# A change to a kernel

A Trainium2 kernel in Tile. Each change is traced through the code before it is run; then its result is given, and at the end why.

## The inputs

From the reference program:

~~~python
D_MODEL = 2048
BATCH = 1
SEQ = 256
DEPTH = 1
CHUNK = 64
N_META = 16
EPS = 1e-5
ALPHA = (2 * DEPTH) ** 0.25
BETA = (8 * DEPTH) ** -0.25
MIX_WIDTH = D_MODEL
MIX_A = MIX_WIDTH // 2
MIX_B = MIX_WIDTH - MIX_A
A_HEAD_DIM = 128
A_HEADS = MIX_A // A_HEAD_DIM
A_KV_RANK = 256
IDX_HEADS = 16
IDX_DIM = 64
TOPK_MAX = 256
Q_BLOCK = 128
REL_BUCKETS = 32
REL_MAX_DIST = 128
G_HEADS = 4
G_VAL_DIM = MIX_B // G_HEADS
G_KEY_DIM = G_VAL_DIM // 2
G_GATE_RANK = 16
G_GATE_NORM = 16.0
P_HEADS = 8
P_NKEYS = 128
P_NEXPERTS = P_NKEYS * P_NKEYS
P_QDIM = 256
P_TOPK = 16
P_BLOCK = 256
SPLITS = (A_HEADS * A_HEAD_DIM,
          A_KV_RANK,
          IDX_HEADS * IDX_DIM,
          IDX_DIM,
          IDX_HEADS,
          G_HEADS * G_KEY_DIM,
          G_HEADS * G_KEY_DIM,
          G_HEADS * G_VAL_DIM,
          G_GATE_RANK,
          G_HEADS * G_VAL_DIM)
IN_COLS = sum(SPLITS)
kernel_name = 'hybrid_dsa_gla_peer_stream_encoder'
_drawn_inputs = setup_inputs
def setup_inputs(seed: int = 0) -> dict:
    key = jax.random.key(seed)
    ks = jax.random.split(key, 20)
    f32 = jnp.float32
    def nrm(k, shape, scale):
        return jax.random.normal(k, shape, f32) * scale
    return {
        'x': nrm(ks[0], (BATCH, SEQ, D_MODEL), 1.0),
        'meta_tokens': nrm(ks[1], (N_META, D_MODEL), 1.0),
        'ln0_g': 1.0 + nrm(ks[2], (D_MODEL,), 0.02),
        'ln0_b': nrm(ks[3], (D_MODEL,), 0.02),
        'rel_bias': nrm(ks[4], (REL_BUCKETS, A_HEADS), 0.5),
        'w_in': nrm(ks[5], (DEPTH, D_MODEL, IN_COLS), D_MODEL ** -0.5),
        'w_uk': nrm(ks[6], (DEPTH, A_HEADS, A_KV_RANK, A_HEAD_DIM), A_HEAD_DIM ** -0.5),
        'w_uv': nrm(ks[7], (DEPTH, A_HEADS, A_KV_RANK, A_HEAD_DIM), A_KV_RANK ** -0.5),
        'w_gk2': nrm(ks[8], (DEPTH, G_GATE_RANK, G_HEADS * G_KEY_DIM), G_GATE_RANK ** -0.5),
        'b_gk': nrm(ks[9], (DEPTH, G_HEADS * G_KEY_DIM), 0.1),
        'gla_norm_g': 1.0 + nrm(ks[10], (DEPTH, G_VAL_DIM), 0.02),
        'w_out': nrm(ks[11], (DEPTH, MIX_WIDTH, D_MODEL), BETA * MIX_WIDTH ** -0.5),
        'ln1_g': 1.0 + nrm(ks[12], (DEPTH, D_MODEL), 0.02),
        'ln1_b': nrm(ks[13], (DEPTH, D_MODEL), 0.02),
        'w_pq': nrm(ks[14], (DEPTH, D_MODEL, P_HEADS * P_QDIM), D_MODEL ** -0.5),
        'sub_keys': nrm(ks[15], (DEPTH, P_HEADS, 2, P_NKEYS, P_QDIM // 2), (P_QDIM // 2) ** -0.5),
        'u_tab': nrm(ks[16], (DEPTH, P_NEXPERTS, D_MODEL), D_MODEL ** -0.5),
        'v_tab': nrm(ks[17], (DEPTH, P_NEXPERTS, D_MODEL), BETA * P_HEADS ** -0.5),
        'ln2_g': 1.0 + nrm(ks[18], (DEPTH, D_MODEL), 0.02),
        'ln2_b': nrm(ks[19], (DEPTH, D_MODEL), 0.02),
    }
def setup_inputs(seed=0):
    import zlib
    import numpy as np
    out = dict(_drawn_inputs(seed))
    spreads = {}
    factors = {'b_gk': 4.405, 'gla_norm_g': 19.332, 'ln2_g': 22.971, 'ln2_b': 23.523, 'rel_bias': 4.792}
    for name, (base, spread) in spreads.items():
        noise = np.random.default_rng([zlib.crc32(name.encode()), seed]).standard_normal(out[name].shape)
        drawn = base * np.exp(spread * noise) if base else spread * noise
        out[name] = __import__('jax').numpy.asarray(drawn.astype(out[name].dtype))
    for name, factor in factors.items():
        out[name] = (out[name] * factor).astype(out[name].dtype)
    return out
~~~

## The kernel

This version passes the check below. Parts that the changes do not touch are left out, as marked.

~~~python
from collections import deque
from contextlib import ExitStack
import numpy as np
import concourse.bass as bass
import concourse.tile as tile
from concourse import mybir
from concourse._compat import with_exitstack
F32 = mybir.dt.float32
F32R = mybir.dt.float32r
F16 = mybir.dt.float16
BF16 = mybir.dt.bfloat16
U8 = mybir.dt.uint8
U32 = mybir.dt.uint32
AF = mybir.ActivationFunctionType
ALU = mybir.AluOpType
AX = mybir.AxisListType
P = 128
D = 2048
KT = 16
NM = 16
S = 256
L = NM + S
EPS = 1e-5
ALPHA = 2.0 ** 0.25
NEG = -3.0e38
TOPK = 64
# ... lines 27 to 39 stand in the diff
    sm = ctx.enter_context(tc.tile_pool(name="sm", bufs=2))
    psp = ctx.enter_context(tc.tile_pool(name="psp", bufs=8, space=bass.MemoryType.PSUM))
    dram = ctx.enter_context(tc.tile_pool(name="dram", bufs=1, space=bass.MemoryType.DRAM))
    def psum():
        return psp.tile([P, 512], F32, name="ps")
    def tmp():
        return sm.tile([P, L], F32, name="tmp", bufs=8)
    queue = deque()
    active = []
    wait = [0]
    def add(gen, gap=1, alone=False):
        queue.append((gen, gap, alone))
    def step():
        for u in list(active):
            try:
                next(u)
            except StopIteration:
                active.remove(u)
        wait[0] -= 1
        if queue and wait[0] <= 0 and (not queue[0][2] or not active):
            u, gap, _ = queue.popleft()
            wait[0] = gap
            try:
                next(u)
                active.append(u)
            except StopIteration:
                pass
    def drain():
        while queue or active:
            step()
    pool_part = [0]
    def load(src):
        raw = st.tile([P, D], F32, name="raw", bufs=2)
# ... lines 73 to 76 left out
    def split(raw, pin=False):
        order = tc.keep_in_program_order if pin else lambda ins: ins
        wh = st.tile([P, D], F32R, name="wh", bufs=2)
        wl = st.tile([P, D], F32R, name="wl", bufs=2)
        cut = D - pool_part[0]
        H = D // 2
        nc.scalar.copy(out=wh[:, :H], in_=raw[:, :H])
        order(nc.vector.tensor_tensor(out=wl[:, :H], in0=raw[:, :H], in1=wh[:, :H].bitcast(F32), op=ALU.subtract))
        def rest():
            nc.scalar.copy(out=wh[:, H:], in_=raw[:, H:])
            if cut > H:
                order(nc.vector.tensor_tensor(out=wl[:, H:cut], in0=raw[:, H:cut], in1=wh[:, H:cut].bitcast(F32), op=ALU.subtract))
            if cut < D:
                nc.gpsimd.tensor_tensor(out=wl[:, cut:], in0=raw[:, cut:], in1=wh[:, cut:].bitcast(F32), op=ALU.subtract)
        rests.append(rest)
# ... lines 92 to 99 left out
    def run(tiles, after=()):
        srcs = [t[0] for t in tiles] + list(after)
        for i, (src, use) in enumerate(tiles):
            w = ahead.pop() if ahead else load_split(src)
            while rests:
                rests.pop()()
            if i + 1 < len(srcs):
                ahead.append(load_split(srcs[i + 1]))
            use(*w)
# ... lines 109 to 112 left out
    def project(wh, wl, hT, lo, hi):
        ps = psum()[:, :hi - lo]
        for kt in range(KT):
            ks = slice(kt * P, (kt + 1) * P)
            mm3(ps, wh[:, ks], wl[:, ks], hT[:, kt, 0, lo:hi], hT[:, kt, 1, lo:hi], kt == 0, kt == KT - 1)
# ... lines 118 to 120 left out
    def project_wide(wh, wl, hT):
        ps = psum()
        for kt in range(KT):
            wk, rk = wh[:, kt * P:(kt + 1) * P], wl[:, kt * P:(kt + 1) * P]
            if kt:
                nc.tensor.matmul(ps[:, :S], rk, hT[:, kt, 0, :S], start=False, stop=False)
            nc.tensor.matmul(ps.rearrange("p (x t) -> p x t", x=2), wk, hT[:, kt, :, :S], start=kt == 0, stop=kt == KT - 1)
            if kt == 0:
                nc.tensor.matmul(ps[:, :S], rk, hT[:, kt, 0, :S], start=False, stop=False)
            if kt % 4 == 3 and kt < KT - 1:
                tick(kt // 4)
        low, out = tmp(), tmp()
        nc.scalar.copy(out=low[:, :S], in_=ps[:, S:])
        nc.vector.tensor_tensor(out=out[:, :S], in0=ps[:, :S], in1=low[:, :S], op=ALU.add)
        return out[:, :S]
    ident = const.tile([P, P], F32, name="ident")
    lnp = const.tile([P, 4, KT], F32, name="lnp")
    nc.sync.dma_start(out=ident, in_=a["c_ident"])
# ... lines 139 to 142 left out
    def rsqrt_steps(out, v, scale):
        n, m = out.shape
        w = sm.tile([P, 3, 8], F32, name="rsq")
        vv, r, t = w[:n, 0, :m], w[:n, 1, :m], w[:n, 2, :m]
        nc.vector.tensor_scalar(out=vv, in0=v, scalar1=scale, scalar2=EPS, op0=ALU.mult, op1=ALU.add)
        nc.vector.tensor_scalar(out=t.bitcast(U32), in0=vv.bitcast(U32), scalar1=1, scalar2=None, op0=ALU.logical_shift_right)
        nc.vector.tensor_scalar(out=r.bitcast(U32), in0=t.bitcast(U32), scalar1=-1.0, scalar2=float(0x5F3759DF), op0=ALU.mult, op1=ALU.add)
        for it in range(3):
            if m == 1:
                nc.vector.scalar_tensor_tensor(out=t, in0=r, scalar=vv, in1=r, op0=ALU.mult, op1=ALU.mult)
            else:
                nc.vector.tensor_tensor(out=t, in0=vv, in1=r, op=ALU.mult)
                nc.vector.tensor_tensor(out=t, in0=t, in1=r, op=ALU.mult)
            nc.vector.tensor_scalar(out=t, in0=t, scalar1=-0.5, scalar2=1.5, op0=ALU.mult, op1=ALU.add)
# ... lines 157 to 174 left out
    mem = g.tile([P, 24576], F32, name="mem")
# ... lines 176 to 191 left out
    iqT, ckvT, aqT, yB = take(8, S), take(2, L), take(8, S), take(8, S)
    yA = aqT
    o = aqT.rearrange("p (t h) v -> p t h v", t=2)
    gkT, vG, gqT, b, kd = take(GW), take(3, 1024), take(4, S), take(GW), take(3, 512)
    AT = [take(4, P) for t in range(2)]
    rst = take(GW // 2).bitcast(BF16)
    wu2 = mem[:, off[0] - 9376:off[0] - 9376 + 2 * D]
    wu = [mem[:, off[0] - 9376 + D * i:off[0] - 9376 + D * (i + 1)] for i in range(2)]
# ... lines 200 to 207 left out
    xm, junk = arena[:NM, 4096:6144], mem[:NM, 12800:14848]
    xs = [arena[:, t * D:(t + 1) * D] for t in range(2)]
    xT = mem[:, 8000:8000 + KT * L].rearrange("p (k t) -> p k t", k=KT)
# ... lines 211 to 213 left out
    mvs = const.tile([P, 2, 3], F32, name="mvs")
    nc.gpsimd.memset(mvs, 1.0)
    part = sm.tile([P, 4], F32, name="part")
    nc.scalar.activation(out=junk, in_=xm, func=AF.Identity, accum_out=part[:NM, 0:1])
    nc.scalar.mul(out=part[:NM, 1:2], in_=part[:NM, 0:1], mul=-1.0 / D)
    nc.scalar.mul(out=mvs[:NM, 0, 2:3], in_=part[:NM, 0:1], mul=1.0 / D)
    nc.scalar.activation(out=junk, in_=xm, func=AF.Square, bias=part[:NM, 1:2], accum_out=part[:NM, 2:3])
    nc.scalar.mul(out=mvs[:NM, 1, 2:3], in_=part[:NM, 2:3], mul=1.0 / D)
    for t in range(2):
        stt = sm.tile([P, 4, 6], F32, name="bnst")
# ... lines 224 to 229 left out
    pss = [psum(), psum()]
    def spread(x):
        for i, (lo, n) in enumerate(((NM, P), (NM + P, P), (0, NM))):
            col = arena[:, 6144 + P * (2 * i + x):6144 + P * (2 * i + x + 1)]
            nc.scalar.copy(out=col[:n], in_=mvs[:n, x, i:i + 1].broadcast_to([n, P]))
            nc.tensor.matmul(pss[x][:, lo:lo + n], col[:n], ident[:n, :n], start=True, stop=True)
    spread(0)
    mean = tmp()
# ... lines 238 to 240 left out
    ahead.append(split(w0, True))
    hT = g.tile([P, KT, 2, L], F32R, name="actT")
    for kt in range(KT):
        if kt == 6:
            rests.pop()()
        xk, full = xT[:, kt], tmp()
        (nc.vector if kt % 4 == 0 else nc.gpsimd).tensor_tensor(out=xk, in0=xk, in1=mean, op=ALU.subtract)
        nc.vector.tensor_tensor(out=xk, in0=xk, in1=pss[1][:, :L], op=ALU.mult)
        nc.scalar.activation(out=full, in_=xk, func=AF.Identity, scale=lnp[:, 0, kt:kt + 1], bias=lnp[:, 1, kt:kt + 1])
# ... lines 250 to 253 left out
        nc.vector.tensor_tensor(out=hT[:, kt, 1], in0=full, in1=hT[:, kt, 0].bitcast(F32), op=ALU.subtract)
# ... lines 255 to 259 left out
    negI = const.tile([P, P], BF16, name="negI")
    flip = const.tile([P, P], F32, name="flip")
    wgk = const.tile([80, 512], F32, name="wgk")
    glp = const.tile([P, 6], F32, name="glp")
    lev = const.tile([P, 7, P], U8, name="lev")
    levf = mem[:, 11264:12160]
    nc.gpsimd.dma_start(out=wgk[64:80], in_=a["w_gk2"])
    nc.gpsimd.dma_start(out=glp, in_=a["gla_p"])
    bvd = dram.tile([8, 400], F32, name="bvd")
    def parameters():
        rb = yB[:32, 0, :8]
        nc.gpsimd.dma_start(out=rb, in_=a["rel_bias"])
        oneh = yB.rearrange("p h s -> p (h s)")[:32, 256:656]
        nc.gpsimd.dma_start(out=oneh, in_=a["c_bucket"])
        nc.gpsimd.dma_start(out=flip, in_=a["c_flip"])
        nc.gpsimd.dma_start(out=levf, in_=a["c_lev"])
        yield
        yield
        yield
        nc.scalar.mul(out=negI, in_=ident, mul=-1.0e30)
        ps = psum()
        nc.tensor.matmul(ps[:8, :400], rb, oneh, start=True, stop=True)
        yield
        bv = yB.rearrange("p h s -> p (h s)")[:8, 768:1168]
# ... lines 284 to 289 stand in the diff
        nc.vector.tensor_copy(out=ikT[:64], in_=ps[:64])
        nc.gpsimd.dma_start(out=ikT[64:], in_=ikT[:64])
        step()
    def index_weights():
        ps = psum()
        for t in range(2):
            nc.tensor.transpose(out=ps[:, t * 16:(t + 1) * 16], in_=misc[96:112, NM + t * P:NM + (t + 1) * P], identity=ident[96:112, 96:112])
        yield
        nc.vector.tensor_copy(out=iw, in_=ps[:, :32].rearrange("p (t i) -> p t i", t=2))
    def use_gk(h):
        def f(wh, wl):
            ps = project(wh, wl, hT, 0, L)
            m, x = gview(gkT)
            nc.scalar.copy(out=m[:, h], in_=ps[:, :NM])
            nc.scalar.copy(out=x[:, h], in_=ps[:, NM:])
            step()
        return f
    def use_gv(j):
        def f(wh, wl):
            ps = project(wh, wl, hT, 0, L)
            gvT = tmp()
            nc.scalar.copy(out=gvT, in_=ps)
            active.append(turn(j, gvT))
            step()
        return f
    def turn(j, gvT):
        yield
        ps = psum()
        for i, (k0, k1) in enumerate(KTILES):
            nc.tensor.transpose(out=ps[:k1 - k0, i * P:(i + 1) * P], in_=gvT[:, k0:k1], identity=ident)
# ... lines 320 to 322 left out
    def use_copy(dst, lo, scale=1.0):
        def f(wh, wl):
            nc.scalar.mul(out=dst, in_=project(wh, wl, hT, lo, L), mul=scale)
            step()
        return f
    def use_aq(h):
        def f(wh, wl):
            nc.scalar.mul(out=aqT[:, h], in_=project(wh, wl, hT, NM, L), mul=128.0 ** -0.5)
            for t in range(2):
                add(attend(h, t), 2)
            step()
        return f
    def use_go(j):
        def f(wh, wl):
            ps = project(wh, wl, hT, NM, L)
            sl = tmp()
            nc.scalar.activation(out=sl[:, :S], in_=ps, func=AF.Silu)
            nc.vector.tensor_tensor(out=yB[:, j], in0=yB[:, j], in1=sl[:, :S], op=ALU.mult)
            step()
        return f
    el = const.tile([P, 16], F32, name="el")
    def gates():
# ... lines 345 to 347 left out
        for h in range(4):
            ps = psum()
            nc.tensor.matmul(ps[:, :L], wgk[64:80, h * P:(h + 1) * P], misc[64:80], start=True, stop=True)
            pss.append(ps)
        yield
        for h, ps in enumerate(pss):
# ... lines 354 to 358 left out
        nc.scalar.activation(out=e1, in_=e1, func=AF.Exp, scale=-1.0)
        yield
        nc.scalar.activation(out=e1, in_=e1, func=AF.Ln, bias=1.0)
        yield
        yield
        nc.vector.scalar_tensor_tensor(out=zb, in0=zb, scalar=0.0, in1=e1, op0=ALU.min, op1=ALU.subtract)
        nc.vector.tensor_tensor_scan(out=b, data0=rst, data1=zb, initial=0.0, op0=ALU.mult, op1=ALU.add)
        yield
        e2 = ws[2]
        for lo, n, w in ((0, 4, NM), (XM, 16, 64)):
            v = cview(b[:, lo:lo + n * w], w)
            nc.vector.tensor_tensor(out=cview(e2[:, lo:lo + n * w], w), in0=v, in1=v[:, :, w - 1:w].broadcast_to([P, n, w]), op=ALU.subtract)
        yield
        nc.scalar.activation(out=e2, in_=e2, func=AF.Exp, scale=-1.0 / 16)
        nc.scalar.activation(out=el, in_=cview(bx, 64)[:, :, 63:64].rearrange("p c m -> p (c m)"), func=AF.Exp, scale=1.0 / 16)
    def decayed_keys():
        e2 = ws[2]
        nc.vector.tensor_tensor(out=e2, in0=e2, in1=gkT, op=ALU.mult)
# ... lines 377 to 379 left out
        for i in range(3):
            ps = psum()
            n = NM if i == 0 else P
            for h in range(4):
                src = e2m[:, h] if i == 0 else e2x[:, h, (i - 1) * P:i * P]
                nc.tensor.transpose(out=ps[:n, h * P:(h + 1) * P], in_=src, identity=ident)
            pss.append(ps[:n])
        yield
        for i, ps in enumerate(pss):
# ... lines 389 to 413 left out
        for t, ps in enumerate(pss):
# ... lines 415 to 423 left out
    def chunk(c):
# ... lines 425 to 435 left out
        for h, ps in enumerate(pss):
# ... lines 437 to 441 left out
        rows = slice(64 * (c % 2), 64 * (c % 2) + 64)
# ... lines 443 to 474 left out
        for hf, ps in enumerate(pss):
# ... lines 476 to 490 left out
        for h, ps in zip(hs, pss):
            nc.scalar.copy(out=band[:, h], in_=ps[:, :L])
    def keys(hs):
        pss = []
        for h in hs:
# ... lines 496 to 498 left out
            pss.append(ps)
        yield
        for h, ps in zip(hs, pss):
            nc.scalar.copy(out=kT[:, h], in_=ps[:, :L])
    def values(i):
        k0, k1 = KTILES[i]
        pss = []
        for c in range(2):
            ps = psum()
            for r in range(2):
                nc.tensor.matmul(ps[:k1 - k0], ckvT[:, r, k0:k1], wu[1][:, r * 1024 + c * 512:r * 1024 + (c + 1) * 512], start=r == 0, stop=r == 1)
            pss.append(ps)
        yield
        for c, ps in enumerate(pss):
            nc.scalar.copy(out=vA[:k1 - k0, i, c * 512:(c + 1) * 512], in_=ps[:k1 - k0])
    score = [sm.tile([P, L], F32, name="acc") for _ in range(2)]
    work = [sm.tile([P, L], F32, name="work") for _ in range(2)]
    nsel = [sm.tile([P, L], BF16, name="nsel") for _ in range(2)]
    def index_heads(t, hds):
# ... lines 518 to 520 left out
        for hd in hds:
            hs = slice(64 * (hd % 2), 64 * (hd % 2) + 64)
            ps = psum()
            nc.tensor.matmul(ps[:, :nk], iqT[hs, hd // 2, t * P:(t + 1) * P], ikT[hs, :nk], start=True, stop=True)
            pss.append(ps)
        yield
        rls = []
        for ps in pss:
            rl = tmp()
            nc.scalar.activation(out=rl[:, :nk], in_=ps[:, :nk], func=AF.Relu, scale=1.0 / 32.0)
            rls.append(rl)
        yield
        for hd, rl in zip(hds, rls):
            if hd == 0:
                nc.vector.tensor_scalar(out=acc[:, :nk], in0=rl[:, :nk], scalar1=iw[:, t, 0:1], scalar2=None, op0=ALU.mult)
            else:
                nc.vector.scalar_tensor_tensor(out=acc[:, :nk], in0=rl[:, :nk], scalar=iw[:, t, hd:hd + 1], in1=acc[:, :nk], op0=ALU.mult, op1=ALU.add)
    def choose(t):
# ... lines 539 to 541 left out
        for i in range(TOPK // 8):
            m8 = sm.tile([P, 8], F32, name="m8")
# ... lines 544 to 548 left out
        nc.vector.tensor_tensor(out=nsel[t][:, :nk], in0=wk[:, :nk], in1=acc[:, :nk], op=ALU.is_equal)
    def attend(h, t):
        nk = KTILES[t + 1][1]
        qs = slice(t * P, (t + 1) * P)
        ps = psum()
# ... lines 554 to 556 left out
        lg = tmp()
        mx = sm.tile([P, 4], F32, name="mx", bufs=4)
        nc.vector.tensor_tensor_reduce(out=lg[:, :nk], in0=ps[:, :nk], in1=band[:, h, L - nk:], scale=1.0, scalar=NEG,
                                       op0=ALU.add, op1=ALU.max, accum_out=mx[:, 0:1])
        nc.vector.tensor_scalar(out=mx[:, 1:2], in0=mx[:, 0:1], scalar1=-1.0, scalar2=None, op0=ALU.mult)
        yield
        nc.scalar.activation(out=lg[:, :nk], in_=lg[:, :nk], func=AF.Exp, bias=mx[:, 1:2], accum_out=mx[:, 2:3])
        yield
        nc.vector.reciprocal(out=mx[:, 3:4], in_=mx[:, 2:3])
        nc.vector.tensor_scalar(out=lg[:, :nk], in0=lg[:, :nk], scalar1=mx[:, 3:4], scalar2=None, op0=ALU.mult)
        yield
        pst = psum()
        for i in range(t + 2):
            k0, k1 = KTILES[i]
            nc.tensor.transpose(out=pst[:k1 - k0, i * P:(i + 1) * P], in_=lg[:, k0:k1], identity=ident)
        yield
        pT = sm.tile([P, 3, P], F32, name="pT")
# ... lines 574 to 576 left out
        ps = psum()
# ... lines 578 to 581 left out
        nc.vector.tensor_copy(out=yA[:, h, qs], in_=ps[:, :P])
    xr = wu2.rearrange("p (t d) -> p t d", t=2)
    def affine(dst, i, row):
        nc.gpsimd.dma_start(out=row, in_=a["ln_rows"][i:i + 1, :].broadcast_to([P, D]))
        for t in range(2):
            nc.gpsimd.tensor_tensor(out=dst[:, t], in0=dst[:, t], in1=row, op=ALU.mult if i % 2 == 0 else ALU.add)
    def residual():
        nc.gpsimd.dma_start(out=xr, in_=a["x"].rearrange("(t p) d -> p t d", p=P))
        for t in range(2):
            nc.vector.tensor_scalar(out=xr[:, t], in0=xr[:, t], scalar1=mvs[:, 0, t:t + 1], scalar2=mvs[:, 1, t:t + 1], op0=ALU.subtract, op1=ALU.mult)
        affine(xr, 0, mem[:, 18784:20832])
        affine(xr, 1, mem[:, 20832:22880])
    w_out = [a["w_out"][c, q] for c in range(4) for q in range(4)]
    run([(w_in[0], use_misc)], [w_in[1]])
    add(gates())
    add(index_weights())
    add(parameters())
    run([(w_in[1 + h], use_gk(h)) for h in range(4)], [w_in[5]])
    add(decayed_keys(), 3)
    run([(w_in[5 + h], use_copy(gqT[:, h], NM, 128.0 ** -0.5)) for h in range(4)], [w_in[9]])
    for li, s_ in ((6, 0), (0, 32), (1, 16), (2, 8), (3, 4), (4, 2), (5, 1)):
        add(level(li, s_), 4)
    run([(w_in[9 + j], use_gv(j)) for j in range(8)], [w_in[17]])
    add(queries_decayed(), alone=True)
    for c in range(4):
        add(chunk(c), alone=True)
    add(out_norm(), alone=True)
    for h in range(4):
        add(out_transposed(h), alone=h == 0)
    add(load_bands(), alone=True)
    run([(w_in[17 + j], use_copy(iqT[:, j], NM)) for j in range(8)], [w_in[25]])
    run([(w_in[25 + j], use_copy(ckvT[:, j], 0)) for j in range(2)], [w_in[27]])
    for t in range(2):
# ... lines 615 to 617 left out
        add(choose(t), alone=True)
    for i in range(3):
        add(values(i))
    run([(w_in[27 + j], use_go(j)) for j in range(8)], [w_in[35]])
    drain()
    residual()
    run([(w_in[35 + j], use_aq(j)) for j in range(8)], [w_out[2]])
    yT = g.tile([P, KT, 2, L], F32R, name="actT")
    def split_y(src, k0):
        for i in range(4):
            ks, js = slice(k0 + 2 * i, k0 + 2 * i + 2), slice(2 * i, 2 * i + 2)
            nc.scalar.copy(out=yT[:, ks, 0, :S], in_=src[:, js])
            nc.vector.tensor_tensor(out=yT[:, ks, 1, :S], in0=src[:, js], in1=yT[:, ks, 0, :S].bitcast(F32), op=ALU.subtract)
    pm = {}
    st1 = [sm.tile([P, 4, 6], F32, name="bnst") for _ in range(2)]
    QS = (2, 3, 0, 1)
    def use_out(c, q):
        first, last = q == QS[0], q == QS[3]
        def f(wh, wl):
            if first:
                pm[c] = [psum(), psum()]
                if c == 0:
                    split_y(yB, 8)
            if q == QS[2] and c == 0:
                drain()
                split_y(yA, 0)
            for t, k in [(t, k) for t in range(2) for k in range(4)]:
                ts_, ks = slice(t * P, (t + 1) * P), slice(k * 512, (k + 1) * 512)
                kt = 4 * q + k
                nc.tensor.matmul(pm[c][t], yT[:, kt, 0, ts_], wh[:, ks], start=first and k == 0, stop=False)
                nc.tensor.matmul(pm[c][t], yT[:, kt, 0, ts_], wl[:, ks], start=False, stop=False)
                nc.tensor.matmul(pm[c][t], yT[:, kt, 1, ts_], wh[:, ks], start=False, stop=last and k == 3)
                if k % 2:
                    tick(2 * t + k // 2)
                if last and k == 3:
                    cs = slice(c * 512, (c + 1) * 512)
                    nc.vector.scalar_tensor_tensor(out=xr[:, t, cs], in0=xr[:, t, cs], scalar=ALPHA, in1=pm[c][t], op0=ALU.mult, op1=ALU.add)
                    stats(st1[t], xr[:, t], P, c)
                    if c == 3:
                        normalize(st1[t], xr[:, t], P)
        return f
    w_pq = a["w_pq"]
    run([(w_out[4 * c + q], use_out(c, q)) for c in range(4) for q in QS], [w_pq[0]])
    hT = g.tile([P, KT, 2, L], F32R, name="actT")
    for kt in range(KT):
        ps = psum()
        for t in range(2):
            nc.tensor.transpose(out=ps[:, t * P:(t + 1) * P], in_=xr[:, t, kt * P:(kt + 1) * P], identity=ident)
# ... lines 666 to 694 stand in the diff
        nc.vector.match_replace(out=wk[:, :n], in_to_replace=v[:, :8], in_values=src, imm_value=-3.2e38)
        nc.vector.max(out=v[:, 8:], in_=wk[:, :n])
        nc.vector.max_index(out=i[:, :8], in_max=v[:, :8], in_values=src)
        nc.vector.max_index(out=i[:, 8:], in_max=v[:, 8:], in_values=wk[:, :n])
    qh = {}
    def use_pq(j):
        def f(wh, wl):
            qh[j] = tmp()
            nc.scalar.copy(out=qh[j][:, :S], in_=project(wh, wl, hT, 0, S))
            if j % 2:
                for t in range(2):
                    active.append(scores(j // 2, t))
            step()
        return f
    def scores(h, t):
        yield
        ps = psum()
# ... lines 712 to 720 stand in the diff
        for c in range(2):
            top16(v16[:, c], ix[:, t, c, hs], sc[:, c * P:(c + 1) * P], P)
            yield
        cand = sm.tile([P, 256], F32, name="cand", tag="work")
        nc.vector.tensor_tensor(out=cand.rearrange("p (a b) -> p a b", a=16), in0=v16[:, 0].unsqueeze(2).broadcast_to([P, 16, 16]),
# ... lines 726 to 799 stand in the diff
            step()
        return f
    def block(j):
        return max(k for k in range(len(BLOCKS)) if STARTS[k] <= j)
    pv = []
    st2 = [sm.tile([P, 4, 6], F32, name="bnst") for _ in range(2)]
    wv = {}
    def weigh(j):
        gt = gts[(j // 2) % 2]
        nc.sync.dma_start(out=gt, in_=gd[j:j + 2].rearrange("j p t -> p j t"))
        bk = block(j)
        buf, i = act[bk % 2], j - STARTS[bk]
        nc.vector.tensor_tensor(out=gt, in0=gt, in1=buf[:, i:i + 2], op=ALU.mult)
        for k in range(2):
            wh_ = g.tile([P, S], F32R, name="vwh", bufs=2)
            wl_ = g.tile([P, S], F32R, name="vwl", bufs=2)
            nc.scalar.copy(out=wh_, in_=gt[:, k])
            nc.vector.tensor_tensor(out=wl_, in0=gt[:, k], in1=wh_.bitcast(F32), op=ALU.subtract)
            wv[j + k] = wh_, wl_
    def use_v(j):
        bk = block(j)
        i, last = j - STARTS[bk], j == STARTS[bk] + BLOCKS[bk] - 1
        def half(t, tiles):
            ts_ = slice(t * P, (t + 1) * P)
            for c in range(4):
                cs = slice(c * 512, (c + 1) * 512)
                if c % 2:
                    tick(2 * t + c // 2)
                for jj, (vh, vl) in tiles:
                    wh_, wl_ = wv[jj]
                    mm3(pv[t * 4 + c], wh_[:, ts_], wl_[:, ts_], vh[:, cs], vl[:, cs], jj == STARTS[bk], jj == j and last)
                if last:
                    dst = acc[:, t, cs]
                    if bk == 0:
                        nc.vector.scalar_tensor_tensor(out=dst, in0=dst, scalar=ALPHA, in1=pv[t * 4 + c], op0=ALU.mult, op1=ALU.add)
# ... lines 835 to 838 left out
        def f(*v):
            if j % 2 == 0:
                weigh(j)
            if i == 0:
                pv[:] = [psum() for _ in range(8)]
            half(0, [(j, v)])
            if j == P - 2:
                kept.append((j, v))
            elif j == P - 1:
                ln2_finish(0)
                half(1, kept + [(j, v)])
                ln2_finish(1)
            else:
                half(1, [(j, v)])
        return f
    kept = []
    row2 = [mem[:, D * i:D * (i + 1)] for i in range(2)]
    def ln2_finish(t):
        mv = sm.tile([P, 2], F32, name="bnmv")
        nc.vector.bn_aggr(out=mv, in_=st2[t])
        rsqrt_eps(mv[:, 1:2], mv[:, 1:2], 1.0)
        nb_ = sm.tile([P, 1], F32, name="nb")
        nc.vector.scalar_tensor_tensor(out=nb_, in0=mv[:, 0:1], scalar=-1.0, in1=mv[:, 1:2], op0=ALU.mult, op1=ALU.mult)
        for q in (3, 0, 1, 2):
            cs = slice(q * 512, (q + 1) * 512)
            dst, gr, br = acc[:, t, cs], row2[0][:, cs], row2[1][:, cs]
            if q == 3:
                nc.scalar.activation(out=dst, in_=dst, func=AF.Identity, scale=mv[:, 1:2], bias=nb_)
                nc.gpsimd.tensor_tensor(out=dst, in0=dst, in1=gr, op=ALU.mult)
                nc.gpsimd.tensor_tensor(out=dst, in0=dst, in1=br, op=ALU.add)
            else:
                nc.vector.scalar_tensor_tensor(out=dst, in0=dst, scalar=mv[:, 0:1], in1=gr, op0=ALU.subtract, op1=ALU.mult)
# ... lines 871 to 891 stand in the diff
            for t in range(2):
                for c in range(4):
# ... lines 894 to 912 stand in the diff
        if last:
            for i in range(2):
# ... lines 915 to 923 stand in the diff
    j, i = np.arange(P)[:, None], np.arange(P)[None, :]
    m = []
    for s in (32, 16, 8, 4, 2, 1):
        m.append((j // (2 * s) == i // (2 * s)) & (j % (2 * s) < s) & (i % (2 * s) >= s))
    m.append(j == i)
    return np.ascontiguousarray(np.stack(m, 1).astype(np.float32).reshape(P, 7 * P))
def bucket_onehot():
    rel = np.arange(400) - 271
    n = np.abs(rel)
    nf = np.maximum(n, 1).astype(np.float32)
    large = 8 + (np.log(nf / np.float32(8)) / np.float32(np.log(16.0)) * np.float32(8)).astype(np.int32)
    b = np.where(rel > 0, 16, 0) + np.where(n < 8, n, np.minimum(large, 15))
    return (b[None, :] == np.arange(32)[:, None]).astype(np.float32)
def layouts(i):
    f = lambda v: np.ascontiguousarray(v)
# ... lines 939 to 941 left out
    o["x_t"] = f(np.concatenate([o["meta_tokens"], o["x"]], 0).reshape(L, KT, P).transpose(2, 1, 0))
    rows = np.stack([i["ln0_g"], i["ln0_b"], i["ln1_g"][0], i["ln1_b"][0], i["ln2_g"][0], i["ln2_b"][0]])
    o["ln_rows"] = f(rows)
    o["lnp"] = f(rows[:4].reshape(4, KT, P).transpose(2, 0, 1))
    w = i["w_in"][0]
    off = np.cumsum((0, 1024, 256, 1024, 64, 16, 512, 512, 1024, 16, 1024))
    names = ("aq", "ckv", "iq", "ik", "iw", "gq", "gk", "gv", "gr", "go")
    c = {n: w[:, off[j]:off[j + 1]] for j, n in enumerate(names)}
    z = np.zeros((D, 16), w.dtype)
    misc = np.concatenate([c["ik"], c["gr"], z, c["iw"], z], 1)
    allw = np.concatenate([misc, c["gk"], c["gq"], c["gv"], c["iq"], c["ckv"], c["go"], c["aq"]], 1)
    n = allw.shape[1] // P
    o["w_in"] = f(allw.reshape(KT, P, n, P).transpose(2, 1, 0, 3).reshape(n, P, D))
    o["rel_bias"] = i["rel_bias"]
    o["w_uk"] = f(i["w_uk"][0].reshape(8, 2, P, P).transpose(2, 1, 0, 3).reshape(P, D))
    o["w_uv"] = f(i["w_uv"][0].reshape(8, 2, P, P).transpose(2, 1, 0, 3).reshape(P, D))
    o["w_out"] = f(i["w_out"][0].reshape(4, 4, P, 4, 512).transpose(3, 0, 2, 1, 4).reshape(4, 4, P, D))
    o["w_pq"] = f(i["w_pq"][0].reshape(KT, P, 16, P).transpose(2, 1, 0, 3).reshape(16, P, D))
# ... lines 960 to 966 stand in the diff
    o["c_lev"] = level_masks()
    o["c_bucket"] = bucket_onehot()
    o["c_ident"] = np.eye(P, dtype=np.float32)
    return o
def kernel(**inputs):
    import concourse.bacc as bacc
    from concourse.bass_utils import run_bass_kernel_spmd
    nc = bacc.Bacc("TRN2", target_bir_lowering=False, num_devices=1)
    arrays = layouts({k: np.asarray(v) for k, v in inputs.items()})
    aps = {n: nc.dram_tensor(n, v.shape, mybir.dt.from_np(v.dtype), kind="ExternalInput").ap() for n, v in arrays.items()}
    aps["out"] = nc.dram_tensor("out", (S, D), F32, kind="ExternalOutput").ap()
# ... lines 978 to 980 left out
    return np.asarray(r.results[0]["out"]).reshape(1, S, D)
~~~

## The check

Each version is built for the chip and then run in the instruction-level simulator with its race detector on. The run must end, and the outputs must be finite and agree with the reference within bounds. A version can fail by a data race, a semaphore race, a deadlock, NaN or inf, wrong values, a read of memory that it has not written, or a refusal by the build. The simulator fills memory that was never written with NaN and refuses most reads of bytes that still belong to an earlier tile. Tile gives a tile its slot at its first write; tiles of one tag take their slots in the order in which the code first writes them, while other ready work may be reordered; a deadlock over slots is found when the kernel is built. The race detector takes semaphore waits and drains, with what follows from them, as order. Queue order serves between TensorE's matmuls and transposes, except in the row-tile case below; on another engine it does not order a compute instruction's write after an earlier compute instruction's read, whatever the distance. It also counts as data races, when nothing orders them, two engines on one PSUM bank and 32-partition quadrant, reads included; two matmuls from different row tiles of one tiling mode into one bank and quadrant; and two Pool instructions in which different Q7 cores both read or both write the same 16 partitions, the cores being counted from each operand's start partition. A wait on an engine's compute instruction covers its earlier compute instructions. Most reads of SBUF or PSUM bytes last written under another tensor's name are refused, padding included.

## Change 1, to the kernel above

~~~diff
--- before.py
+++ after.py
@@ -27,13 +27,16 @@
 KTILES = ((0, 16), (16, 144), (144, 272))
 XM = 4 * NM
 GW = 4 * L
-BLOCKS = (18, 18, 16, 16, 16, 16, 16, 12)
+BLOCKS = (24, 24, 24, 24, 20, 12)
 STARTS = tuple(sum(BLOCKS[:i]) for i in range(len(BLOCKS)))
 POOL_PART = 1024
+NPOOL = 6
+GAP, GAP2 = 5, 5
 @with_exitstack
 def hybrid_layer(ctx: ExitStack, tc: tile.TileContext, a: dict):
     nc = tc.nc
-    ctx.enter_context(tc.manual_schedule(engines={mybir.EngineType.Pool}))
+    pool_order = tc.manual_schedule(engines={mybir.EngineType.Pool})
+    pool_order.__enter__()
     const = ctx.enter_context(tc.tile_pool(name="const", bufs=1))
     st = ctx.enter_context(tc.tile_pool(name="st", bufs=1))
     g = ctx.enter_context(tc.tile_pool(name="g", bufs=1))
@@ -284,6 +287,15 @@
         nc.vector.tensor_copy(out=bv, in_=ps[:8, :400])
         nc.gpsimd.dma_start(out=bvd, in_=bv)
         nc.gpsimd.tensor_copy(out=lev.rearrange("p l i -> p (l i)"), in_=levf)
+    gd = dram.tile([P, P, S], F32, name="gd")
+    def zero_fill():
+        z = mem[:, 24064:24576]
+        nc.gpsimd.memset(z, 0.0)
+        rows = gd.rearrange("(n a) p t -> n p a t", a=8)
+        for n in range(16):
+            nc.sync.dma_start(out=rows[n], in_=z[:, :S].unsqueeze(1).broadcast_to([P, 8, S]))
+            for _ in range(8):
+                yield
     def use_misc(wh, wl):
         ps = project(wh, wl, hT, 0, L)
         nc.scalar.copy(out=misc, in_=ps)
@@ -666,29 +678,19 @@
         to_split(ps[:, :S], kt, 2, hT, S)
     acc = xr
     assert off[0] - 9376 == 14688
-    stage = mem[:, :8192].rearrange("p (i t) -> p i t", t=P)
-    act = [mem[:, lo:lo + 4608].rearrange("p (j t) -> p j t", t=S) for lo in (8192, 18784)]
-    ohs = []
-    for i in range(2):
-        v = mem[:, 12800 + 640 * i:13440 + 640 * i].bitcast(F16)
-        ohs.append((v[:, :512].rearrange("p (i t) -> p i t", t=4), v[:, 512:768].rearrange("p (i t) -> p i t", t=4),
-                    v[:, 768:1280].rearrange("p (x i t) -> p x i t", x=2, t=4)))
-    gts = [mem[:, lo:lo + 512].rearrange("p (j t) -> p j t", t=S) for lo in (14080, 23392)]
-    eqs = [mem[:, 1024 * i:1024 * i + 1024].bitcast(F16).rearrange("p (a k) -> p a k", a=16) for i in range(2)]
-    io16 = mem[:, 2048:3072].bitcast(F16).rearrange("p (a k) -> p a k", a=16)
-    pcs = [mem[:, 3072 + 128 * i:3200 + 128 * i] for i in range(2)]
-    pfs = [mem[:, 3328 + 128 * i:3456 + 128 * i].bitcast(F16).rearrange("p (x k) -> p x k", x=2) for i in range(2)]
-    sels = [mem[:, 3584 + 256 * t:3840 + 256 * t].rearrange("p (x k) -> p x k", x=2) for t in range(2)]
-    skT = mem[:, 4096:6144]
-    tv = mem[:, 23392:23648].rearrange("p (t k) -> p t k", t=2)
-    pos = mem[:, 23648:23904].bitcast(U32).rearrange("p (t k) -> p t k", t=2)
-    ix = mem[:, 23904:24416].bitcast(U32).rearrange("p (t c k) -> p t c k", t=2, c=2)
-    nc.gpsimd.dma_start(out=skT, in_=a["sub_keys"])
-    iof = tmp()
-    nc.gpsimd.dma_start(out=iof[:, :P], in_=a["c_iota"])
-    iot = const.tile([P, P, 4], F16, name="iot")
-    nc.vector.tensor_copy(out=iot, in_=iof[:, :P].unsqueeze(2).broadcast_to([P, P, 4]))
-    nc.vector.tensor_copy(out=io16, in_=iof[:, :16].unsqueeze(2).broadcast_to([P, 16, P]))
+    act = [mem[:, lo:lo + 6144].rearrange("p (j t) -> p j t", t=S) for lo in (0, 6144)]
+    scs = mem[:, 18784:22880].rearrange("p (i k) -> p i k", i=16)
+    tv = mem[:, 22880:23136].rearrange("p (t k) -> p t k", t=2)
+    pos = mem[:, 23136:23392].bitcast(U32).rearrange("p (t k) -> p t k", t=2)
+    ix = mem[:, 23392:23904].bitcast(U32).rearrange("p (t c k) -> p t c k", t=2, c=2)
+    rows = mem[:, 23904:24160].bitcast(U32).rearrange("p (t k) -> p t k", t=2)
+    gts = [mem[:, lo:lo + 512].rearrange("p (j t) -> p j t", t=S) for lo in (14080, 12288)]
+    skT = mem[:, 6144:8192]
+    nc.sync.dma_start(out=skT, in_=a["sub_keys"])
+    iof = const.tile([P, 18], F32, name="iof")
+    nc.sync.dma_start(out=iof, in_=a["c_iota"])
+    io16 = const.tile([P, 16, 16], F16, name="io16")
+    nc.vector.tensor_copy(out=io16, in_=iof[:, :16].unsqueeze(2).broadcast_to([P, 16, 16]))
     def top16(v, i, src, n):
         wk = sm.tile([P, 256], F32, name="wk", tag="acc")
         nc.vector.max(out=v[:, :8], in_=src)
@@ -712,9 +714,13 @@
         for c in range(2):
             nc.tensor.matmul(ps[:, c * P:(c + 1) * P], qh[2 * h + c][:, t * P:(t + 1) * P], skT[:, (2 * h + c) * P:(2 * h + c + 1) * P], start=True, stop=True)
         yield
-        sc = mem[:, 18784 + 256 * (2 * h + t):19040 + 256 * (2 * h + t)]
+        sc = scs[:, 2 * h + t]
         nc.scalar.copy(out=sc, in_=ps[:, :256])
-        add(choose_experts(h, t, sc), 4)
+        add(choose_experts(h, t, sc), GAP)
+        if t == 1:
+            add(weights(h))
+            for tt in range(2):
+                add(place(h, tt), GAP2)
     def choose_experts(h, t, sc):
         v16 = sm.tile([P, 2, 16], F32, name="v16")
         hs = slice(h * 16, (h + 1) * 16)
@@ -726,74 +732,44 @@
                                 in1=v16[:, 1].unsqueeze(1).broadcast_to([P, 16, 16]), op=ALU.add)
         yield
         top16(tv[:, t, hs], pos[:, t, hs], cand, 256)
-    def expert_weights(t):
-        tvt = tv[:, t].rearrange("p (h k) -> p h k", k=16)
-        z = sm.tile([P, 8], F32, name="z")
-        nc.vector.tensor_copy(out=z.unsqueeze(2), in_=tvt[:, :, 0:1])
-        nc.vector.tensor_tensor(out=tvt, in0=tvt, in1=z.unsqueeze(2).broadcast_to([P, 8, 16]), op=ALU.subtract)
-        yield
-        nc.scalar.activation(out=tv[:, t], in_=tv[:, t], func=AF.Exp)
-        yield
-        z = sm.tile([P, 8], F32, name="z")
-        nc.vector.tensor_reduce(out=z, in_=tvt, axis=AX.X, op=ALU.add)
-        nc.vector.reciprocal(out=z, in_=z)
-        nc.vector.tensor_tensor(out=tvt, in0=tvt, in1=z.unsqueeze(2).broadcast_to([P, 8, 16]), op=ALU.mult)
-    def expert_index(t, c):
-        pc = pcs[c].bitcast(U32)
-        if c == 0:
-            nc.vector.tensor_scalar(out=pc, in0=pos[:, t], scalar1=4, scalar2=None, op0=ALU.logical_shift_right)
-        else:
-            nc.vector.tensor_scalar(out=pc, in0=pos[:, t], scalar1=15, scalar2=None, op0=ALU.bitwise_and)
-        pf = pfs[c]
-        nc.vector.tensor_copy(out=pf[:, 0], in_=pc)
-        nc.vector.tensor_copy(out=pf[:, 1], in_=ix[:, t, c])
-        yield
-        eq = eqs[c]
-        nc.vector.tensor_tensor(out=eq, in0=pf[:, 0].unsqueeze(1).broadcast_to([P, 16, P]), in1=io16, op=ALU.is_equal)
-        yield
-        nc.vector.tensor_tensor(out=eq.rearrange("p a (h k) -> p a h k", k=16), in0=eq.rearrange("p a (h k) -> p a h k", k=16),
-                                in1=pf[:, 1].rearrange("p (h a) -> p a h", a=16).unsqueeze(3).broadcast_to([P, 16, 8, 16]), op=ALU.mult)
-        yield
-        nc.vector.tensor_reduce(out=sels[t][:, c], in_=eq.rearrange("p a k -> p k a"), axis=AX.X, op=ALU.add)
-    gi = const.tile([P, 4, S], F16, name="gi")
-    def expert_picks(t):
-        ts_ = slice(t * P, (t + 1) * P)
-        ps = psum()
-        nc.tensor.transpose(out=ps[:, :P], in_=sels[t][:, 0], identity=ident)
-        nc.tensor.transpose(out=ps[:, P:2 * P], in_=sels[t][:, 1], identity=ident)
-        nc.tensor.transpose(out=ps[:, 2 * P:3 * P], in_=tv[:, t], identity=ident)
-        yield
-        nc.vector.tensor_copy(out=gi[:, :2, ts_], in_=ps[:, :2 * P].rearrange("p (x t) -> p x t", x=2))
-        gs = tmp()
-        nc.scalar.mul(out=gs[:, :P], in_=ps[:, 2 * P:3 * P], mul=4096.0)
-        yield
-        nc.vector.tensor_copy(out=gi[:, 2, ts_], in_=gs[:, :P])
-        nc.vector.tensor_tensor(out=gi[:, 3, ts_], in0=gs[:, :P], in1=gi[:, 2, ts_], op=ALU.subtract)
-    gd = dram.tile([P, P, S], F32, name="gd")
-    def spread_weights(half, t0):
-        def bc(x, n):
-            return gi[:, x, t0:t0 + 4].unsqueeze(1).broadcast_to([P, n, 4])
-        o2, o1, og = ohs[(t0 // 4) % 2]
-        nc.vector.tensor_tensor(out=o2, in0=iot, in1=bc(1, P), op=ALU.is_equal)
-        nc.vector.tensor_tensor(out=o1, in0=iot[:, half * 64:half * 64 + 64], in1=bc(0, 64), op=ALU.is_equal)
-        for x in range(2):
-            nc.vector.tensor_tensor(out=og[:, x], in0=o1, in1=bc(2 + x, 64), op=ALU.mult)
-        yield
-        yield
-        ps = psum()
-        for k in range(4):
-            nc.tensor.matmul(ps[:, k * 64:(k + 1) * 64], o2[:, :, k], og[:, 0, :, k], start=True, stop=False)
-            nc.tensor.matmul(ps[:, k * 64:(k + 1) * 64], o2[:, :, k], og[:, 1, :, k], start=False, stop=True)
-        yield
-        tt = t0 % P
-        nc.scalar.mul(out=stage[:, :, tt:tt + 4], in_=ps[:, :256].rearrange("p (t i) -> p i t", t=4), mul=1.0 / 4096)
-        if tt == P - 4:
-            yield
-            for q in range(4):
-                nc.sync.dma_start(out=gd[half * 64 + 16 * q:half * 64 + 16 * q + 16, :, t0 - tt:t0 - tt + P].rearrange("i p t -> p i t"),
-                                  in_=stage[:, 16 * q:16 * q + 16])
-                for _ in range(4 if t0 < P else 3):
-                    yield
+    def weights(h):
+        hs = slice(h * 16, (h + 1) * 16)
+        z = sm.tile([P, 2, 2], F32, name="z")
+        nc.scalar.mul(out=z[:, :, 0:1], in_=tv[:, :, h * 16:h * 16 + 1], mul=-1.0)
+        for t in range(2):
+            nc.scalar.activation(out=tv[:, t, hs], in_=tv[:, t, hs], func=AF.Exp, bias=z[:, t, 0:1], accum_out=z[:, t, 1:2])
+        yield
+        nc.vector.reciprocal(out=z[:, :, 1:2], in_=z[:, :, 1:2])
+        nc.vector.tensor_tensor(out=tv[:, :, hs], in0=tv[:, :, hs], in1=z[:, :, 1:2].broadcast_to([P, 2, 16]), op=ALU.mult)
+    scattered = []
+    flat = gd.rearrange("i p (t x) -> (i p t) x", x=1)
+    def place(h, t):
+        hs = slice(h * 16, (h + 1) * 16)
+        lo = 12800 + 512 * t
+        pc = mem[:, lo:lo + 32].bitcast(U32).rearrange("p (c k) -> p c k", c=2)
+        pf = mem[:, lo + 32:lo + 64].bitcast(F16).rearrange("p (c k) -> p c k", c=4)
+        sel = mem[:, lo + 64:lo + 128].rearrange("p (c k) -> p c k", c=4)
+        eq = mem[:, lo + 128:lo + 384].bitcast(F16).rearrange("p (c a k) -> p c a k", c=2, a=16)
+        nc.vector.tensor_scalar(out=pc[:, 0], in0=pos[:, t, hs], scalar1=4, scalar2=None, op0=ALU.logical_shift_right)
+        nc.vector.tensor_scalar(out=pc[:, 1], in0=pos[:, t, hs], scalar1=15, scalar2=None, op0=ALU.bitwise_and)
+        nc.vector.tensor_copy(out=pf[:, 2:], in_=ix[:, t, :, hs])
+        nc.vector.tensor_copy(out=pf[:, :2], in_=pc)
+        yield
+        nc.vector.tensor_tensor(out=eq, in0=pf[:, :2].unsqueeze(2).broadcast_to([P, 2, 16, 16]), in1=io16.unsqueeze(1).broadcast_to([P, 2, 16, 16]), op=ALU.is_equal)
+        nc.vector.tensor_tensor(out=eq, in0=eq, in1=pf[:, 2:].unsqueeze(3).broadcast_to([P, 2, 16, 16]), op=ALU.mult)
+        yield
+        nc.vector.tensor_reduce(out=sel[:, :2], in_=eq.rearrange("p c a k -> p c k a"), axis=AX.X, op=ALU.add)
+        yield
+        nc.vector.scalar_tensor_tensor(out=sel[:, 2], in0=sel[:, 0], scalar=float(P), in1=sel[:, 1], op0=ALU.mult, op1=ALU.add)
+        nc.vector.tensor_scalar(out=rows[:, t, hs], in0=sel[:, 2], scalar1=float(S), scalar2=iof[:, 16 + t:17 + t], op0=ALU.mult, op1=ALU.add)
+        yield
+        for k in range(h * 16, h * 16 + 16):
+            s = nc.gpsimd.indirect_dma_start(out=flat, out_offset=bass.IndirectOffsetOnAxis(ap=rows[:, t, k:k + 1], axis=0),
+                                             in_=tv[:, t, k:k + 1], in_offset=None, compute_op=ALU.add)
+            for h2, t2, other in scattered:
+                if t2 != t or h2 == h:
+                    tc.declare_no_dep(s.ins, other.ins, reason="other tokens or other experts")
+            scattered.append((h, t, s))
     def use_u(dst, wide):
         def f(wh, wl):
             nc.scalar.activation(out=dst, in_=project_wide(wh, wl, hT) if wide else project(wh, wl, hT, 0, S), func=AF.Gelu_apprx_tanh)
@@ -871,21 +847,17 @@
                 nc.vector.scalar_tensor_tensor(out=dst, in0=dst, scalar=mv[:, 1:2], in1=br, op0=ALU.mult, op1=ALU.add)
             (nc.scalar if q % 2 else nc.sync).dma_start(out=a["out"][t * P:(t + 1) * P, cs], in_=dst)
     u_tab, v_tab = a["u_tab"], a["v_tab"]
+    pool_order.__exit__(None, None, None)
     pool_part[0] = POOL_PART
-    run([(w_pq[j], use_pq(j)) for j in range(16)], [u_tab[0]])
+    run([(w_pq[j], use_pq(j)) for j in range(NPOOL)], [w_pq[NPOOL]])
+    pool_part[0] = 0
+    run([(w_pq[j], use_pq(j)) for j in range(NPOOL, 16)], [u_tab[0]])
     for _ in range(3):
         step()
-    for t in range(2):
-        add(expert_weights(t), 1, alone=t == 0)
-    for t in range(2):
-        for c in range(2):
-            add(expert_index(t, c), 5)
-    for t in range(2):
-        add(expert_picks(t), 2 + 2 * t)
     def affines():
-        rows = [mem[:, 18784 + D * i:18784 + D * (i + 1)] for i in range(2)]
+        rows = [mem[:, 8192 + D * i:8192 + D * (i + 1)] for i in range(2)]
         for i in range(2):
-            nc.gpsimd.dma_start(out=rows[i], in_=a["ln_rows"][2 + i:3 + i, :].broadcast_to([P, D]))
+            nc.sync.dma_start(out=rows[i], in_=a["ln_rows"][2 + i:3 + i, :].broadcast_to([P, D]))
         for _ in range(4):
             yield
         for row, op in zip(rows, (ALU.mult, ALU.add)):
@@ -894,19 +866,13 @@
                     cs = slice(c * 512, (c + 1) * 512)
                     nc.vector.tensor_tensor(out=acc[:, t, cs], in0=acc[:, t, cs], in1=row[:, cs], op=op)
                     yield
-    for t0 in range(0, S, 4):
-        add(spread_weights(0, t0), 18 if t0 == P - 4 else 1)
-        if t0 == 16:
-            add(affines())
+    add(affines())
     def u_tiles(k):
         return [(u_tab[STARTS[k] + i], use_u(act[k % 2][:, i], k > 1)) for i in range(BLOCKS[k])]
     nb = len(BLOCKS)
     uu = u_tiles(0) + u_tiles(1)
-    run(uu[:-4], [uu[-4][0]])
-    pool_part[0] = 0
-    run(uu[-4:], [v_tab[0]])
+    run(uu, [v_tab[0]])
     drain()
-    pool_part[0] = 0
     for k in range(nb):
         more = k + 2 < nb
         last = k + 1 == nb
@@ -915,9 +881,6 @@
                 nc.sync.dma_start(out=row2[i], in_=a["ln_rows"][4 + i:5 + i, :].broadcast_to([P, D]))
         run([(v_tab[j], use_v(j)) for j in range(STARTS[k], STARTS[k] + BLOCKS[k])], [] if last else [u_tab[STARTS[k + 2]] if more else v_tab[STARTS[k + 1]]])
         if more:
-            if k < 2:
-                for t0 in range(k * P, k * P + P, 4):
-                    add(spread_weights(1, t0), 1)
             run(u_tiles(k + 2), [v_tab[STARTS[k + 1]]])
             drain()
 def level_masks():
@@ -960,7 +923,7 @@
     o["sub_keys"] = f(i["sub_keys"][0].transpose(3, 0, 1, 2).reshape(P, D))
     o["u_tab"] = f(i["u_tab"][0].reshape(P, P, KT, P).transpose(0, 3, 2, 1).reshape(P, P, D))
     o["v_tab"] = i["v_tab"][0].reshape(P, P, D)
-    o["c_iota"] = np.ascontiguousarray(np.broadcast_to(np.arange(P, dtype=np.float32), (P, P)))
+    o["c_iota"] = f(np.concatenate([np.broadcast_to(np.arange(16, dtype=np.float32), (P, 16)), np.arange(S, dtype=np.float32).reshape(2, P).T], 1))
     o["w_gk2"] = i["w_gk2"][0]
     o["gla_p"] = f(np.concatenate([i["b_gk"][0].reshape(4, P), i["gla_norm_g"][0].reshape(2, P)], 0).T)
     o["c_flip"] = np.ascontiguousarray(np.eye(P, dtype=np.float32)[::-1])
~~~

### Trace

1. Hunks in order.
 - BLOCKS goes from eight blocks to (24, 24, 24, 24, 20, 12); NPOOL, GAP and GAP2 are new. Pool's manual schedule is now entered by hand.
 - The DRAM tile `gd` [128, 128, 256] moves up, and a generator `zero_fill` is defined beside it, using `mem[:, 24064:24576]`.
 - The `mem` layout after LN1 is rebuilt: `act`, `scs`, `tv`, `pos`, `ix`, `rows`, `gts`, `skT`; consts `iof`, `io16`. `iot` and `gi` go.
 - `scores` queues `choose_experts`, `weights`, `place`.
 - The one-hot matmuls and `stage` stores into `gd` go; `place` scatters with accumulating indirect DMAs.
 - `pool_order.__exit__`, the `w_pq` runs, `affines` and the u/v loops change.
 - `c_iota` becomes [128, 18].

2. Blocks. 24·4 + 20 + 12 = 128, and STARTS are 0, 24, 48, 72, 96, 116, all even. `weigh(j)` takes j and j + 1 from one block, which even starts and lengths keep inside it. One block needs 24·256 = 6144 columns, which is the size of each `act` view. The final `j == P - 2` and `P - 1` lie in the block of 12. This closes.

3. Regions of `mem`, in columns: `act` 0–6144 and 6144–12288, `gts[1]` 12288–12800, `place` scratch 12800–13184 and 13312–13696, `gts[0]` 14080–14592, `xr` 14688–18784, `scs` 18784–22880, `tv` to 23136, `pos` to 23392, `ix` to 23904, `rows` to 24160. `scs` is 16·256 = 4096, which fits. Do `skT` (6144–8192) and the affine rows (8192–12288) collide with `act[1]`? Both lie inside it, but all are views of the one tile `mem`, so Tile orders overlapping accesses as the code has them, and `skT` and the affine rows are read in code before block 1 writes their columns. The last `row2` loads into 0–4096 while block 5 is in `act[1]`; block 4, in `act[0]`, was consumed by earlier code. Closed. Const space shrinks: `iot` (1024 B) and `gi` (2048 B) leave, `iof` (72 B) and `io16` (512 B) arrive.

4. Queue order for h = 0. `scores(0, 0)` adds `choose_experts(0, 0)`; `scores(0, 1)` adds `choose_experts(0, 1)`, `weights(0)`, `place(0, 0)`, `place(0, 1)`. Could `weights` read `tv` before the last `top16` writes it in code order? The printed yields of `choose_experts` give four trips: c = 0, c = 1, `cand`, then the final `top16`. With gap 5 the next unit starts five steps later, after the fourth trip. `weights` finishes on its second trip; `place` issues its DMAs on its fifth. So `tv` and `rows` are written in code before they are read. The middle head 3 and last head 7 follow the same pattern, and `drain()` before the first v tile empties the queue.

5. Operands of `place`. `pc` is 2·16 words, `pf` 4·16 fp16 in 32 words, `eq` 2·16·16 fp16 in 256 words; the ranges 32, 64, 128 and 384 agree. The index is at most 16383·256 + 255 = 4194303, below 2^24, so exact under the fp32 arithmetic that the Trainium skill gives for VectorE. `iof[:, 16 + t]` holds t·128 + p, which matches `c_iota`'s second part. The flat row is (expert·256 + token), which matches the `gd` layout [i, p, t].

6. Accumulation between DMAs. `declare_no_dep` is applied for other tokens or for the same head. Within one head and token the 16 chosen pairs are distinct, and different t gives different tokens, so those writes do not share an element. Different heads on the same t keep their dependency. Pool issues the DMA, as the skill requires for an accumulating DMA. The 128 destinations of one DMA have different tokens, hence are unique.

7. Who writes the base value of `gd`? Suspicion: is anything there before the first add? The skill says an accumulating DMA reads its destination and writes it later. Formerly the `stage` stores `gd[half * 64 + 16 * q:...]` wrote all 128·128·256 elements densely; that block is removed. The replacement is `zero_fill`: `nc.gpsimd.memset(z, 0.0)` and sixteen DMAs `nc.sync.dma_start(out=rows[n], ...)`, 16·8 = 128 first-axis rows, which would cover the whole tile.

8. Is `zero_fill` ever started? It contains `yield`, so merely defining or calling it emits nothing; it must go through `add(zero_fill())` or into `active`. The printed calls are `add(gates())`, `add(index_weights())`, `add(parameters())`, `add(decayed_keys(), 3)`, then `level`, `queries_decayed`, `chunk`, `out_norm`, `out_transposed`, `load_bands`, `choose`, `values`, `attend`, and after the change `choose_experts`, `weights`, `place`, `affines`; `turn` and `scores` go into `active`. None is `zero_fill`.

9. Could an unprinted change add it? The hunk headers settle that. After the second hunk the offset is 12 (3 + 9), and the third opens at -666 +678, also 12, so no line was added between. The later hunks are printed in full, and lines left out of the older kernel cannot name a function that did not exist there. The word `zero_fill` therefore occurs only in its definition.

10. Consequence on the first trip. `place(0, 0)`, k = 0, issues 128 accumulating element writes on `flat`. Each reads a 4-byte element of `gd` that nothing has written, which the simulator holds as NaN. The middle trip does the same for other elements. At most 256·128 = 32768 of 4194304 elements are ever touched. Later `weigh(0)` reads all of `gd[0:2]` by DMA into `gt`; most elements were never written by anything. No schedule avoids this, since no writer exists.

11. Remaining places. Moving loads to `nc.sync` is legal. The earlier exit of Pool's schedule removes only an ordering constraint; data dependencies stay. `weights` uses a bias [P, 1] and an accumulator output per t, legal on ScalarE; the final multiply has equal shapes [P, 2, 16]. No fault is seen here.

12. Weighing. The layout, index and queue-gap suspicions closed. The missing start of `zero_fill` is certain, and is met at the first accumulating scatter, before any output. The forecast is a read of never-written DRAM; NaN in the output is the same fault seen later, and is the nearest alternative label.

Verdict before the run: it reads memory that it has not written, or goes out of bounds (chance of passing: 4 in 100).

### Result

The version produced NaN or inf.

~~~text
NonfiniteError: gd_256 has 65536 nan elements, 100%
~~~

## Trying a fix

Steps 8 to 10 found this: `zero_fill` is never queued. The 65536 NaN elements, 100%, fit `weigh`'s load `gd[j:j + 2]`, 2·128·256. The repair queues it once, after the last `alone` unit, because its 128 yields would hold such units back.

~~~diff
--- before.py
+++ after.py
@@ -634,4 +634,5 @@
     drain()
     residual()
+    add(zero_fill())
     run([(w_in[35 + j], use_aq(j)) for j in range(8)], [w_out[2]])
     yT = g.tile([P, KT, 2, L], F32R, name="actT")
~~~

Sixteen stores of eight expert rows cover all 128 rows of `gd`. The `drain()` in `use_out` emits the rest before any scatter and before `rows` reuses columns 24064 to 24160. The queue is empty there and later units are not `alone`, so nothing is held up. The main risk is a second fault, hidden so far: `declare_no_dep` may leave a scatter, or the load in `weigh`, without a needed wait. Chance of passing: 84 in 100.

The patched version passed the check.

The patched version passed, on the check's simulator and not on a chip. The run confirms that starting `zero_fill` was all the check still asked for, and the forecast doubt about `declare_no_dep` did not come true. The patch cures the fault and keeps the scatters.

## Why change 1 failed

The deciding rules are the check's statement that the simulator fills memory never written with NaN, the Trainium skill's DMA page, by which an accumulate reads its destination and writes it later, and the code: a generator that nothing steps emits nothing. Before the change, the dense stores of `stage` supplied every element of `gd`, so no base value was needed.

The fault is not only the simulator's: nothing in the failing version's code sets the base values of `gd`, so a chip too would use whatever that DRAM held as weights (not run).

The trace in hindsight. Steps 8 and 9 decided it: no call starts `zero_fill`, and the offset 3 + 9 = 12 against -666 +678 excludes an unprinted one. Step 12 is false in "is met at the first accumulating scatter": the count in the message is that of the load in `weigh`, whereas one scatter names 128 elements. No scatter was reported, and the result surfaced as NaN rather than a refused read, the alternative that step 12 named. The other counts hold on recount: 16383·256 + 255 = 4194303, starts 0 to 116, at most 32768 touched elements. The patched version settles the doubts on layout, index and queue gaps for the simulator only. No second fault showed.

To carry over. When dense stores into a DRAM tile give way to accumulating scatters, find the writer of the base values and check that a generator meant to supply them is actually queued and stepped, not only defined.
